# A change to a kernel

A Trainium2 kernel in Tile. Each change is traced through the code before it is run; then its result is given, and at the end why.

## The inputs

From the reference program:

~~~python
D_MODEL = 1024
BATCH = 1
SEQ = 256
DEPTH = 2
N_A_LAYERS = DEPTH // 2
N_B_LAYERS = DEPTH - N_A_LAYERS
PLE_DIM = 256
DN_ALPHA = (2.0 * DEPTH) ** 0.25
DN_BETA = (8.0 * DEPTH) ** -0.25
NORM_EPS = 1e-5
ML_HEADS = 8
ML_QK_DIM = D_MODEL // (2 * ML_HEADS)
ML_V_DIM = D_MODEL // ML_HEADS
ML_CHUNK = 64
ML_Q_END = ML_HEADS * ML_QK_DIM
ML_K_END = 2 * ML_HEADS * ML_QK_DIM
ML_V_END = ML_K_END + ML_HEADS * ML_V_DIM
ML_I_END = ML_V_END + ML_HEADS
ML_F_END = ML_I_END + ML_HEADS
ML_IN_COLS = ML_F_END + D_MODEL
MLA_HEADS = 8
MLA_NOPE_DIM = 128
MLA_ROPE_DIM = 64
MLA_V_DIM = 128
MLA_KV_RANK = 256
MLA_Q_RANK = 384
ROPE_THETA = 10000.0
ATTN_BLOCK = 128
PEER_HEADS = 8
PEER_N_KEYS = 128
PEER_N_EXPERTS = PEER_N_KEYS * PEER_N_KEYS
PEER_KEY_DIM = 256
PEER_HALF = PEER_KEY_DIM // 2
PEER_TOPK = 16
PEER_BLOCK = 128
DEPTH_2 = 1
RET_HEADS = 4
RET_QK_DIM = 128
RET_V_DIM = 256
RET_CHUNK = 128
RET_QK_W = RET_HEADS * RET_QK_DIM
RET_V_W = RET_HEADS * RET_V_DIM
def setup_inputs(seed=0):
    out = dict(first_inputs(seed))
    for name, value in second_inputs(seed + 1).items():
        if name != "x":
            out[name + "_2"] = value
    return out
def setup_inputs(seed=0):
    import zlib
    import numpy as np
    out = dict(_drawn_inputs(seed))
    spreads = {}
    factors = {'kv_norm_g': 4.924, 'b_q_norm_g': 6.532, 'na_rel_bias_2': 8.0, 'ffn2_post_norm_2': 3.654}
    for name, (base, spread) in spreads.items():
        noise = np.random.default_rng([zlib.crc32(name.encode()), seed]).standard_normal(out[name].shape)
        drawn = base * np.exp(spread * noise) if base else spread * noise
        out[name] = __import__('jax').numpy.asarray(drawn.astype(out[name].dtype))
    for name, factor in factors.items():
        out[name] = (out[name] * factor).astype(out[name].dtype)
    return out
~~~

## The kernel

This version passes the check below. Parts that the changes do not touch are left out, as marked.

~~~python
import math
from contextlib import ExitStack
import numpy as np
import concourse.bass as bass
import concourse.tile as tile
from concourse import mybir
F32 = mybir.dt.float32
F32R = mybir.dt.float32r
F16 = mybir.dt.float16
I32 = mybir.dt.int32
U32 = mybir.dt.uint32
AF = mybir.ActivationFunctionType
ALU = mybir.AluOpType
AX = mybir.AxisListType.X
PSUM = bass.MemoryType.PSUM
P = 128
D = 1024
S = 256
NT = S // P
KC = D // P
DEPTH = 2
ALPHA = (2.0 * DEPTH) ** 0.25
LN_EPS = 1e-5
RMS_EPS = 1e-6
NEG = -1e30
LOWEST = -3.0e38
H8 = 8
TOPK = 16
FF = 2816
UNIT = 1024
PI = math.pi
TAIL = 3
PLE_TAIL = 5
FF_TAIL = 6
PACE = 4
GATE_SCALE = 2.0 ** 15
def t_units(w):
    k, n = w.shape
    a = w.reshape(k // P, P, n // P, P).transpose(2, 1, 0, 3)
    return [u.reshape(P, -1) for u in a]
def n_units(w):
    return list(w.reshape(-1, P, w.shape[1]))
def k_units(w, per):
    k, n = w.shape
    a = w.reshape(k // P // per, per, P, n).transpose(0, 2, 1, 3)
    return [u.reshape(P, -1) for u in a]
def half_split(w, heads, dim):
    a = w.reshape(w.shape[0], heads, 2, dim // 2)
    return a[:, :, 0].reshape(w.shape[0], -1), a[:, :, 1].reshape(w.shape[0], -1)
def units_mlstm(i):
    w = i["a_w_in"][0]
    qk = t_units(w[:, :1024])
    og, wo = n_units(w[:, 2064:3088]), n_units(i["a_w_out"][0])
    v = n_units(w[:, 1024:2048])
    out = v[:ML_GATES] + k_units(w[:, 2048:2064], 8) + v[ML_GATES:] + [qk[0], qk[4]]
    for todo in ML_BESIDE:
        for what, n in todo:
            out += [qk[n], qk[4 + n]] if what == "qk" else [{"og": og, "wo": wo}[what][n]]
    return out + wo[KC - TAIL:] + n_units(i["ple_w_proj"][0])
ML_GATES = 5
ML_BESIDE = (
# ... lines 62 to 65 left out
def units_peer(i, layer):
    out = t_units(i["peer_w_q"][layer])
    u = i["peer_u"][layer].reshape(P, P, KC, P).transpose(0, 3, 2, 1)
    out += [b.reshape(P, -1) for b in u]
    return out + n_units(i["peer_v"][layer]) + n_units(i["ple_w_gate"][layer])
# ... lines 71 to 81 left out
    of = {
        "kn": kn,
        "qr": [q.reshape(3, P, 256).transpose(1, 0, 2).reshape(P, -1) for q in (q1, q2)],
        "qn": [qn[:, :, h].transpose(1, 0, 2).reshape(P, -1) for h in range(4)],
        "v": n_units(v),
        "wo": n_units(i["b_w_out"][0]),
# ... lines 88 to 91 left out
MLA_BESIDE = (
# ... lines 93 to 95 left out
FF_FIRST = 4
def ffn_order():
    nb = FF // P
    order, ready = [], list(range(FF_FIRST))
    for j in range(FF_FIRST, nb):
        order.append(("in", j))
        outs = [o for o in ready if o < nb - FF_TAIL][:2] if j > FF_FIRST else []
        order += [("out", o) for o in outs]
        ready = [o for o in ready if o not in outs] + [j]
    return order + [("out", o) for o in ready if o < nb - FF_TAIL]
def units_ffn(i, n):
    wi, wo = i[f"ffn{n}_w_in_2"][0], i[f"ffn{n}_w_out_2"][0]
    g, u, o = t_units(wi[:, :FF]), t_units(wi[:, FF:]), n_units(wo)
    c = FF_FIRST * P
    out = n_units(np.concatenate([wi[:, :c], wi[:, FF:FF + c]], 1))
    for what, j in ffn_order():
        out += [g[j], u[j]] if what == "in" else [o[j]]
    return out + o[-FF_TAIL:]
def units_mix(i):
    w = i["w_mix_in_2"][0]
    c = np.cumsum([0, 512, 512, 1024, 1024, 512, 512, 512, 1024, 1024])
    rq, rk, rv, rg, nq, nk, nv, g1, g2 = (w[:, c[j]:c[j + 1]] for j in range(9))
    out = n_units(rv)
    t = [t_units(x) for m in (rk, rq) for x in half_split(m, 4, 128)]
    for g in range(2):
        out += [t[0][g], t[1][g], t[2][g], t[3][g]]
    out += n_units(rg) + t_units(nk) + t_units(nq) + k_units(nv, 2)
    out += n_units(g1) + n_units(i["w_ret_out_2"][0]) + n_units(g2)
    return out + n_units(i["w_na_out_2"][0]) + n_units(i["w_mix_out_2"][0])
STAGES = ("mlstm", "peer0", "mla", "peer1", "ffn1", "mix", "ffn2")
def units_of(stage, i):
    if stage[:4] == "peer":
        return units_peer(i, int(stage[4]))
    if stage[:3] == "ffn":
        return units_ffn(i, int(stage[3]))
    return {"mlstm": units_mlstm, "mla": units_mla, "mix": units_mix}[stage](i)
def host_constants():
    f = np.float32
    a = np.arange(P)
    c = {}
    c["ident"] = np.eye(P, dtype=f)
    c["iota"] = np.tile(np.arange(P, dtype=f), (P, 1))
    c["after"] = (a[:, None] > a[None, :]).astype(f)
    c["upto"] = (a[:, None] <= a[None, :]).astype(f)
    c["causal"] = np.where(a[None, :] <= a[:, None], f(0), f(NEG)).astype(f)
    sel = np.zeros((H8, H8, P), f)
    sel[a[:H8], a[:H8]] = 1
    c["sel"] = sel.reshape(H8, H8 * P)
    inv = (np.float32(10000.0) ** (-np.arange(0, 64, 2, dtype=f) / f(64))).astype(f)
    c["inv_freq"] = np.tile(inv, 4)[:, None].copy()
    half = 64
    inv2 = (f(1) / (f(10000.0) ** np.linspace(0.0, 1.0, half, dtype=f))).astype(f)
    ang = (np.arange(S, dtype=f)[:, None] * inv2[None, :]).astype(f)
    c["ret_cos"] = np.tile(np.cos(ang).astype(f).T, (2, 1))
    c["ret_sin"] = np.tile(np.sin(ang).astype(f).T, (2, 1))
    t = np.arange(S, dtype=f)[None, :]
    s = np.arange(S, dtype=f)[:, None]
    c["ret_fwd"] = np.maximum(t - s, 0).astype(f)
    c["ret_bwd"] = np.maximum(s - t, 0).astype(f)
    return c
def na_bias(rel):
    q = np.arange(S)
    row, col = q // 64, q % 64
    ri = row[None, :] - row[:, None] + 7
    ci = np.clip(col[None, :] - col[:, None] + 15, 0, 30)
    start = np.clip(col - 8, 0, 48)
    inside = (col[None, :] >= start[:, None]) & (col[None, :] < start[:, None] + 16)
    flat = np.concatenate([rel.reshape(H8, -1), np.full((H8, 1), NEG, rel.dtype)], 1)
    at = np.where(inside, ri * 31 + ci, 15 * 31)
    return np.ascontiguousarray(flat[:, at])
class Ring:
    def __init__(self, size, new):
        self.size, self.new, self.units = size, new, []
class Stream:
    def __init__(self, k, pool, tag, size, widths, src, raw=3, parts=3):
        self.pool = pool
        self.k, self.tag, self.size, self.widths, self.src = k, tag, size, widths, src
        self.n, self.i, self.loaded, self.done, self.oldest = len(widths), 0, 0, 0, 0
        self.raw, self.ahead = raw, parts
        self.raws, self.parts = {}, {}
        self.on_pool, self.on_dma = set(), set()
        self.rings = [Ring(parts, lambda i: [self.tile(i, x, F32R, parts) for x in ("hi", "lo")])]
        self.start, self.until = 0, 0
    def tile(self, i, what, dt, bufs):
        return self.pool.tile([P, self.size], dt, tag=self.tag + what, name=f"{self.tag}{what}{i}", bufs=bufs)
    def extend(self, ring, until):
        self.rings = [self.rings[0], ring]
        self.start, self.until = self.i, until
        self.tail_at(until)
    def tail_at(self, i):
        self.on_pool.update(range(i, i + 2))
    def target(self):
        if self.i < self.until:
            return min(self.i + self.ahead + min((self.i - self.start) // PACE, self.rings[1].size), self.until + self.ahead)
        return self.i + self.ahead
    def load(self, i):
        t = self.tile(i, "raw", F32, self.raw)
        w = self.widths[i]
        self.k.nc.sync.dma_start(out=t[:, :w], in_=self.src[i, :, :w])
        self.raws[i] = t
    def ring(self, i):
        rings = self.rings[:1]
        if i < self.until:
            size = self.rings[1].size
            left = self.until - 1 - i
            if left < size:
                rings = self.rings[1:]
            elif left >= TAIL:
                rings = self.rings[::1 if left // size % 2 else -1]
        for r in rings:
            if len(r.units) < r.size or r.units[-r.size] < self.oldest:
                return r
    def prep(self, i, ring):
        k, w = self.k, self.widths[i]
        t = self.raws.pop(i)
        ring.units.append(i)
        hi, lo = ring.new(i)
        if i in self.on_dma:
            k.nc.scalar.mul(lo[:, :w], t[:, :w], -1.0)
            k.nc.scalar.copy(hi[:, :w], t[:, :w])
            k.nc.gpsimd.dma_start(out=lo[:, :w], in_=self.src[i, :, :w], accum_op=ALU.add)
        else:
            k.split(t[:, :w], hi[:, :w], lo[:, :w], pool=i in self.on_pool)
        self.parts[i] = (hi[:, :w], lo[:, :w])
    def fill(self):
        while self.done < min(self.n, self.target()):
            ring = self.ring(self.done)
            if ring is None:
                break
            self.load_ahead()
            self.prep(self.done, ring)
            self.done += 1
        self.load_ahead()
    def load_ahead(self):
        while self.loaded < min(self.n, self.done + self.raw):
            self.load(self.loaded)
            self.loaded += 1
    def next(self, hold=False):
        if not hold:
            self.oldest = self.i
        self.fill()
        self.i += 1
        return self.parts.pop(self.i - 1)
    def release(self):
        self.oldest += 1
        self.fill()
class Keys(Stream):
    def __init__(self, k, pool, layer, room):
        super().__init__(k, pool, "k", P, [P] * 16, None)
        self.room = room
        for i in range(0, 16, 4):
            c = slice(16 * layer + i, 16 * layer + i + 4)
            k.nc.scalar.dma_start(out=room[:, i:i + 4], in_=k.a["keys"][c].rearrange("i p n -> p i n"))
    def load(self, i):
        self.raws[i] = self.room[:, i]
class Net:
    def __init__(self, tc, ctx, ins, widths, out):
        self.tc, self.nc, self.a, self.out = tc, tc.nc, ins, out
        self.n = 0
        self.late = []
        self.gp = ctx.enter_context(tc.tile_pool(name="gp", bufs=1))
        self.dp = ctx.enter_context(tc.tile_pool(name="dp", bufs=1, space=bass.MemoryType.DRAM))
        self.pp = ctx.enter_context(tc.tile_pool(name="pp", bufs=1, space=PSUM))
        nc = self.nc
        self.w = Stream(self, ctx.enter_context(tc.tile_pool(name="wp", bufs=1)), "w", UNIT, sum(widths, []), ins["wst"])
        self.until = 0
        self.x = [self.gp.tile([P, D], F32, tag=f"x{i}", name=f"x{i}") for i in range(NT)]
        self.ident = self.gp.tile([P, P], F32, tag="ident", name="ident")
        self.mhalf = self.gp.tile([P, 16], F32, tag="mhalf", name="mhalf")
        nc.vector.memset(self.mhalf, -0.5)
        self.scratch = self.gp.tile([P, 1], F32, tag="scratch", name="scratch")
    def start(self, first, gain):
        nc = self.nc
        with self.tc.tile_pool(name="start", bufs=1) as pool:
            nc.scalar.copy(self.mhalf[:, :1], self.mhalf[:, 1:2])
            self.w.load_ahead()
            t = self.t(pool, [P, KC, S], "xTin")
            for k in range(0, KC, 2):
                nc.scalar.dma_start(out=t[:, k:k + 2], in_=self.a["xT"][:, k:k + 2])
# ... lines 275 to 282 left out
            else:
                self.load_x()
                g = self.bcast(pool, gain, D, "preg")
                for ti in range(NT):
                    self.pre_rms(pool, ti, g)()
            if first != STAGES[0]:
                if gain is None:
                    self.load_x()
    def expect(self, func):
        self.tc.keep_in_program_order(self.nc.scalar.activation(self.scratch, self.mhalf[:, :1], func))
    def more(self, pool, tail=TAIL, until=None):
        new = lambda i: [self.t(pool, [P, UNIT], f"more{x}", F32R, bufs=tail) for x in ("hi", "lo")]
        self.w.extend(Ring(tail, new), until or self.until)
    def in_order(self):
        return self.tc.manual_schedule(engines={mybir.EngineType.DVE})
    def load_x(self):
        for i in range(NT):
            self.load(self.x[i], self.a["x"][i * P:(i + 1) * P, :], self.nc.sync)
    def nm(self, s):
        self.n += 1
        return f"{s}_{self.n}"
    def t(self, pool, shape, tag, dt=F32, bufs=1):
        return pool.tile(shape, dt, tag=tag, name=self.nm(tag), bufs=bufs)
    def ps(self):
        return self.pp.tile([P, 512], F32, tag="ps", name=self.nm("ps"), bufs=4)
    def ac(self):
        return self.pp.tile([P, 512], F32, tag="acc", name=self.nm("acc"), bufs=4)
    def acc(self):
        return [[self.ac() for _ in range(2)] for _ in range(NT)]
    def load(self, out, in_, queue=None):
        d = (queue or self.nc.scalar).dma_start(out=out, in_=in_)
        if queue is self.nc.sync:
            self.tc.keep_in_program_order(d)
    def const(self, name, shape, pool):
        t = pool.tile(shape, F32, tag="c_" + name, name=self.nm("c_" + name), bufs=1)
        self.load(t, self.a[name])
        return t
    def bcast(self, pool, ap, n, tag, queue=None):
        t = self.t(pool, [P, n], tag)
        self.load(t, bass.AP(tensor=ap.tensor, offset=ap.offset, ap=[[0, P], [1, n]]), queue)
        return t
    def split(self, src, hi, lo, pool=False):
        self.nc.scalar.copy(hi, src)
        (self.nc.gpsimd if pool else self.nc.vector).tensor_tensor(lo, src, hi.bitcast(F32), op=ALU.subtract)
    def mm(self, ps, a, b, start, stop):
        mm = self.nc.tensor.matmul
        mm(ps, a[0], b[0], start=start, stop=False)
        mm(ps, a[0], b[1], start=False, stop=False)
        mm(ps, a[1], b[0], start=False, stop=stop)
    def new_xT(self, pool=None, tag="xT", chunks=KC, bufs=1):
        pool = pool or self.gp
        t = self.t(pool, [P, 2, chunks, S], tag, F32R, bufs=bufs)
        return t[:, 0], t[:, 1]
    def transpose_split(self, src, xT, ti, c0, n):
        nc = self.nc
        for g in range(0, n, 4):
            m = min(4, n - g)
            ps = self.ps()
            for j in range(m):
                nc.tensor.transpose(ps[:, j * P:(j + 1) * P], src[:, (g + j) * P:(g + j + 1) * P], self.ident)
            v = ps[:, :m * P].rearrange("p (c t) -> p c t", c=m)
            hi = xT[0][:, c0 + g:c0 + g + m, ti * P:(ti + 1) * P]
            lo = xT[1][:, c0 + g:c0 + g + m, ti * P:(ti + 1) * P]
            self.split(v, hi, lo)
    def rstd(self, pool, var, n, eps, more=None):
        t = self.t(pool, [P, n], "rstd", bufs=4)
        if more is None:
            self.nc.vector.tensor_scalar_add(t, var, float(eps))
        else:
            self.nc.vector.tensor_scalar(t, var, more, float(eps), op0=ALU.add, op1=ALU.add)
        self.nc.gpsimd.tensor_tensor(t, t, self.mhalf[:, :n], op=ALU.pow)
        return t
    def cols(self, ps, xT, unit, nk=KC):
        w = [u.rearrange("p (k c) -> p k c", k=nk) for u in unit]
        for k in range(nk):
            self.mm(ps[:, :S], (w[0][:, k], w[1][:, k]), (xT[0][:, k], xT[1][:, k]), k == 0, k == nk - 1)
    def cols_late(self, ps, xT, unit):
        mm = self.nc.tensor.matmul
        w = [u.rearrange("p (k c) -> p k c", k=KC) for u in unit]
        steps = [(0, k, part) for k in range(KC) for part in range(2)] + [(1, k, 0) for k in range(KC)]
        for n, (of, k, part) in enumerate(steps):
            mm(ps[:, :S], w[of][:, k], xT[part][:, k], start=n == 0, stop=n == len(steps) - 1)
    def rows(self, xT, nk=KC, done=None, before=False, then=None):
        acc = self.acc()
        n = nk - self.w.rings[1].size if done else nk
        if done:
            self.w.tail_at(self.w.i + nk)
        if before:
# ... lines 371 to 373 left out
        for k in range(TAIL if before else 0, n):
            self.rows_k(acc, xT, k, self.w.next(), k == 0, k == nk - 1)
        if done:
            self.rows_tail(acc, [(xT, k) for k in range(n, nk)], n == 0, done)
        return acc
    def rows_tail(self, acc, parts, start, done):
        n = len(parts)
        ws = [self.w.next(hold=j > 0) for j in range(n)]
        for ti in range(NT):
            steps = done(ti, acc[ti])
            for h in range(2):
                for j, (xT, k) in enumerate(parts):
                    self.rows_k(acc, xT, k, ws[j], start and j == 0, j == n - 1, (ti,), (h,))
                next(steps)
            if ti:
                self.late.pop(0)()
            self.late.append(next(steps))
        for _ in range(n):
            self.w.release()
    def flush(self):
        while self.late:
            self.late.pop(0)()
    def rows_head(self, acc, xT):
        ws = [self.w.next(hold=k > 0) for k in range(TAIL)]
        for ti in range(NT):
            if ti:
                self.flush()
            for k in range(TAIL):
                self.rows_k(acc, xT, k, ws[k], k == 0, False, (ti,))
                if ti == NT - 1:
                    self.w.release()
    def rows_k(self, acc, xT, k, w, start, stop, tiles=range(NT), halves=range(2)):
        mm = self.nc.tensor.matmul
        for ti in tiles:
            hi, lo = (x[:, k, ti * P:(ti + 1) * P] for x in xT)
            for a, b, first, last in ((hi, 0, start, False), (hi, 1, False, False), (lo, 0, False, stop)):
                for h in halves:
                    mm(acc[ti][h], a, w[b][:, h * 512:(h + 1) * 512], start=first, stop=last)
    def halves(self, t):
        return [t[:, :512], t[:, 512:]]
    def to_xT(self, ti, src):
        if ti == 0:
            self.xT = self.new_xT()
        for h, s in enumerate(self.halves(src)):
            self.transpose_split(s, self.xT, ti, 4 * h, 4)
    def layer_norm(self, pool, gb):
        nc = self.nc
        g, b = (self.halves(t) for t in gb)
        def done(ti, acc):
            x = self.x[ti]
            st = self.t(pool, [P, 2, 6], "lnst", bufs=2)
            for h, xh in enumerate(self.halves(x)):
                nc.vector.scalar_tensor_tensor(xh, xh, ALPHA, acc[h], op0=ALU.mult, op1=ALU.add)
                nc.vector.bn_stats(st[:, h], xh)
                yield
# ... lines 429 to 433 left out
            for h, xh in enumerate(self.halves(x)):
                nc.vector.scalar_tensor_tensor(xh, xh, r, b[h], op0=ALU.mult, op1=ALU.add)
            yield lambda: self.to_xT(ti, x)
        return done
    def pre_rms(self, pool, ti, g):
        nc = self.nc
        y = self.t(pool, [P, D], "rmsy", bufs=2)
        ms = self.t(pool, [P, 2], "rms2", bufs=4)
        for h, xh in enumerate(self.halves(self.x[ti])):
            nc.scalar.activation(self.halves(y)[h], xh, AF.Square, scale=1.0 / 32, accum_out=ms[:, h:h + 1])
        r = self.rstd(pool, ms[:, 0:1], 1, RMS_EPS, ms[:, 1:2])
        for h, xh in enumerate(self.halves(self.x[ti])):
            nc.vector.scalar_tensor_tensor(self.halves(y)[h], xh, r, self.halves(g)[h], op0=ALU.mult, op1=ALU.mult)
        return lambda: self.to_xT(ti, y)
    def post_rms(self, pool, g, factor, pre):
        nc = self.nc
        def done(ti, acc):
            x = self.x[ti]
            y = self.t(pool, [P, D], "posty", bufs=2)
# ... lines 453 to 469 left out
        new = lambda: self.t(pool, [P, n], self.nm("ls"))
# ... lines 471 to 485 left out
    def mlstm(self, gain):
        nc, v, tc = self.nc, self.nc.vector, self.tc
        mm = nc.tensor.matmul
        with tc.tile_pool(name="ml", bufs=1) as pool, self.in_order():
# ... lines 490 to 492 left out
            def values(ks):
                for k in ks:
                    self.rows_k(acc, self.xT, k, self.w.next(), k == 0, k == KC - 1)
# ... lines 496 to 508 left out
            values(range(ML_GATES, ML_GATES + 1))
            def rounded(src, shape, tag):
                t = self.t(pool, shape, tag, F32R)
                nc.scalar.copy(t, src)
                return t
            uptor = rounded(upto, [P, P], "uptor")
# ... lines 515 to 533 left out
            def keep_values():
                for ti in range(NT):
                    for h in range(2):
                        c = slice(h * 512, (h + 1) * 512)
                        self.split(acc[ti][h], vh[:, 0, ti, c], vh[:, 1, ti, c])
            def pair(j, between=None):
                for dst, scale in ((qT, 1.0), (kT, 0.125)):
                    ps = self.ps()
                    self.cols(ps, self.xT, self.w.next())
                    if between:
                        between()
                        between = None
                    nc.scalar.mul(dst[:, 0, j], ps[:, :S], scale)
                    v.scalar_tensor_tensor(dst[:, 1, j], ps[:, :S], scale, dst[:, 0, j].bitcast(F32), op0=ALU.mult, op1=ALU.subtract)
            pair(0, keep_values)
# ... lines 549 to 555 left out
            B = self.t(pool, [P, NT + 1, H8], "B")
            v.tensor_copy(B, ps[:, :24].rearrange("p (a b) -> p a b", a=NT + 1))
            B, own = B[:, :NT], B[:, ::2]
            spans = (slice(0, P), slice(P, P + S))
            at = self.t(pool, [H8, 384], "at")
            ps = self.ps()
            for n, (m, rc) in enumerate(((uptor, 0), (afterr, 0), (uptor, 1))):
                c = slice(n * P, (n + 1) * P)
                for part in range(2):
                    mm(ps[:H8, c], lfr[:, part, rc * 8:(rc + 1) * 8], m, start=part == 0, stop=part == 1)
                v.tensor_tensor(at[:, c], zT[:8, rc * P:(rc + 1) * P], ps[:H8, c], op=ALU.add if n == 1 else ALU.subtract)
            aT = self.t(pool, [H8, 2, 384], "aT", F32R)
            self.split(at, aT[:, 0], aT[:, 1])
# ... lines 569 to 571 left out
            def small(tag, n=NT):
                return self.t(pool, [P, n], tag, bufs=8)
            def s_decay(h):
# ... lines 575 to 579 left out
                for ti in range(NT):
                    v.tensor_reduce(m[:, ti:ti + 1], pd[:, spans[ti]], axis=AX, op=ALU.max)
                v.tensor_tensor(m, m, own[:, :, h], op=ALU.add)
                v.tensor_tensor(m, m, B[:, :, h], op=ALU.max)
                v.tensor_tensor(bias, own[:, :, h], m, op=ALU.subtract)
                wt = self.t(pool, [P, 384], "wt", bufs=4)
                for ti in range(NT):
# ... lines 587 to 608 left out
            def s_turn(h):
                wt, inv = st[h]
                ps = self.ps()
                for j in range(3):
                    nc.tensor.transpose(ps[:, j * P:(j + 1) * P], wt[:, j * P:(j + 1) * P], self.ident)
                PT = self.t(pool, [P, 2, 3 * P], "PT", F32R, bufs=3)
                self.split(ps[:, :3 * P], PT[:, 0], PT[:, 1])
                st[h] = PT, inv
# ... lines 617 to 638 left out
            def s_norm(h):
                y, r, inv = st[h]
                v.tensor_tensor(r, r, inv, op=ALU.mult)
                for ti in range(NT):
                    v.scalar_tensor_tensor(y[:, ti], y[:, ti], r[:, ti:ti + 1], gog[:, ti, h * P:(h + 1) * P], op0=ALU.mult, op1=ALU.mult)
            def s_keep(h):
                y, r, inv = st.pop(h)
                ps = self.ps()
                for ti in range(NT):
                    nc.tensor.transpose(ps[:, ti * P:(ti + 1) * P], y[:, ti], self.ident)
                self.split(ps[:, :S], hT[0][:, h], hT[1][:, h])
            acc = {}
            def beside(what, n):
# ... lines 652 to 656 left out
                xT = self.xT if what == "og" else hT
                self.rows_k(acc[what], xT, n, self.w.next(), n == 0, what == "og" and n == KC - 1)
                if what == "og" and n == KC - 1:
                    for ti in range(NT):
                        for h in range(2):
                            c = slice(h * 512, (h + 1) * 512)
                            nc.scalar.activation(gog[:, ti, c], acc[what][ti][h], AF.Sigmoid)
                    for ti in range(NT):
                        (nc.gpsimd if ti else v).tensor_tensor(gog[:, ti], gog[:, ti], hng, op=ALU.mult)
            stages = [lambda h: None, s_decay, s_scores, s_turn, s_out, s_norm, s_keep]
            self.w.on_pool.update(range(self.w.i + 12, self.w.i + 40))
            for step, todo in enumerate(ML_BESIDE):
                todo = list(todo)
# ... lines 670 to 675 left out
                if step == 10:
                    pT = self.split_pT(pool, pT)
                if step == 3:
                    gb = [self.bcast(pool, self.a[n][0, 0], D, n, queue=nc.sync) for n in ("ln_g", "ln_b")]
                for s in reversed(range(len(stages))):
                    if 0 <= step - s < H8:
                        stages[s](step - s)
                    if todo and s < 5:
                        beside(*todo.pop(0))
            self.rows_tail(acc["wo"], [(hT, k) for k in range(KC - TAIL, KC)], False, self.layer_norm(pool, gb))
            self.proj(pT)
    def topk16(self, rest, vals, idx, src):
        v, n = self.nc.vector, src.shape[-1]
        c = n / 960 + 0.07
        v.max(vals[:, :8], src)
        yield c
        v.max_index(idx[:, :8], vals[:, :8], src)
        yield c
        v.match_replace(rest[:, :n], vals[:, :8], src, LOWEST)
        yield c
        v.max(vals[:, 8:], rest[:, :n])
        yield c
        v.max_index(idx[:, 8:], vals[:, 8:], rest[:, :n])
        yield c
    def peer(self, layer, gain):
        nc, v, tc = self.nc, self.nc.vector, self.tc
        mm = nc.tensor.matmul
        with tc.tile_pool(name="pr", bufs=1) as pool:
            big = self.t(pool, [P, P, S], "big")
            front = ExitStack()
            proj = [self.room(big, n) for n in (10, 11)]
            for ti in range(NT):
                for h in range(2):
                    nc.scalar.copy(self.halves(proj[ti])[h], self.projected[ti][h])
            spill = []
            ip = front.enter_context(tc.tile_pool(name="ix", bufs=1))
            idx = [self.t(ip, [P, S], f"idx{n}", F16) for n in range(2)]
            gT = self.t(ip, [P, 2, S], "gT", F16)
            inner = ExitStack()
            tk = inner.enter_context(tc.tile_pool(name="tk", bufs=1))
            keys = Keys(self, tk, layer, big[:, 48:56].rearrange("p b t -> p (b t)").rearrange("p (i n) -> p i n", i=16))
            iota = self.t(tk, [P, P], "iota")
            nc.scalar.dma_start(out=iota, in_=self.a["iota"])
            ready = [0]
            steps = self.select(tk, big, ready, idx, gT, iota)
            self.w.on_dma.update(range(self.w.i + 16 + 1, self.w.i + 16 + P, 2))
            sc = self.scores_of(big)
            st = {}
            def s_query(hc):
                ps = self.ps()
                self.cols(ps, self.xT, self.w.next())
                q = self.t(tk, [P, 2, S], "q", F32R, bufs=2)
                self.split(ps[:, :S], q[:, 0], q[:, 1])
                spend(steps, 0.4)
                st[hc] = q, keys.next()
            def s_score(hc):
                q, w = st.pop(hc)
                ps = self.ps()
                for ti in range(NT):
                    c = slice(ti * P, (ti + 1) * P)
                    self.mm(ps[:, c], (q[:, 0, c], q[:, 1, c]), w, True, True)
                nc.scalar.copy(sc[:, :, hc], ps[:, :S].rearrange("p (i n) -> p i n", i=NT))
                ready[0] = hc + 1
                spend(steps, 0.5)
            now, late = {"last": None, "start": None}, []
            def block(b):
                ps = self.pp.tile([P, 512], F32, tag="acc", name=self.nm("ub"), bufs=4)
                self.cols_late(ps, self.xT, self.w.next())
                gates, start = now["gates"], now["start"]
                if start is not None:
                    gates.upto(b - 1, Gates.STEPS / (P - 2 - start))
                elif spend(steps, 1.8):
                    inner.close()
                    gates.pool = inner.enter_context(tc.tile_pool(name="gt", bufs=1))
                    now["start"] = b
                if b == P - 2:
                    gates.rest(b - 1)
                self.joins(late)
                if now["last"]:
                    self.activate(big, gates, late, *now["last"])
                now["last"] = b, ps
            def s_first(i):
                s_query(i) if i < 16 else block(i - 16)
            waits = self.x + proj
            def s_second(i):
                if i < 16:
                    s_score(i)
                if 1 <= i <= 4:
                    spill.append(self.spill(waits[i - 1]))
                if i == 8:
                    now["gates"] = Gates(self, big, idx, gT, iota)
            with self.in_order():
                skew([s_first, lambda i: None, s_second], 18)
                for b in range(2, P):
                    block(b)
            gates = now["gates"]
            WB = 4
            W = {0: [self.t(self.gp, [P, WB, S], f"x{p}", F32R) for p in range(2)]}
# ... lines 774 to 779 left out
            vp = front.enter_context(tc.tile_pool(name="vp", bufs=1))
            self.more(vp, 1, self.until - KC)
            acc = self.acc()
            Ws = self.t(self.gp, [P, 2, 2, WB, S], "xT", F32R)
            n = P // WB
            def s_split(g):
                W[g] = [Ws[:, g % 2, p] for p in range(2)]
                self.split(big[:, g * WB:(g + 1) * WB], *W[g])
            def s_out(g):
                for j in range(WB):
                    b = g * WB + j
                    self.rows_k(acc, W[g], j, self.w.next(), b == 0, b == P - 1)
            for g in range(n - 1):
                s_split(g + 1)
                s_out(g)
                if g == 2:
                    gb = [self.bcast(vp, self.a[x][layer, 1], D, x, nc.gpsimd) for x in ("ln_g", "ln_b")]
                    self.x = [self.gp.tile([P, D], F32, tag=f"x{i}", name=self.nm("x")) for i in range(NT)]
                    for ti in range(NT):
                        nc.gpsimd.dma_start(out=self.x[ti], in_=spill[ti])
            parts = [(W[n - 1], j) for j in range(WB)]
            for j in range(WB - TAIL):
# ... lines 802 to 805 left out
    def spill(self, t):
        out = self.dp.tile([P, D], F32, tag=self.nm("sp"), name=self.nm("sp"))
        self.nc.sync.dma_start(out=out, in_=t)
        return out
    def room(self, big, n):
        return big[:, 4 * n:4 * n + 4].rearrange("p b t -> p (b t)")
    def proj(self, pT):
        acc = self.acc()
        ws = [self.w.next(hold=k > 0) for k in range(2)]
        for ti in range(NT):
            for k in range(2):
                self.rows_k(acc, pT, k, ws[k], k == 0, k == 1, (ti,))
        self.flush()
        self.w.release()
        self.projected = acc
    def load_pT(self, pool, layer):
        src = self.t(pool, [P, 2, S], "pin")
        self.load(src, self.a["pT"][layer], self.nc.sync)
        return src
    def split_pT(self, pool, src):
        pT = self.new_xT(pool, "pT", 2)
        self.tc.keep_in_program_order(self.nc.scalar.copy(pT[0], src))
        self.nc.vector.tensor_tensor(pT[1], src, pT[0].bitcast(F32), op=ALU.subtract)
        return pT
    def scores_of(self, big):
        return big[:, P - 16:, :].rearrange("p b t -> p (b t)").rearrange("p (i h n) -> p i h n", i=NT, h=16)
    def activate(self, big, gates, late, b, ps):
        nc = self.nc
        t0 = gates.tokens if gates else 0
        if t0:
            y = self.t(gates.pool, [P, S], "gl", bufs=2)
            nc.scalar.activation(y[:, :t0], ps[:, :t0], AF.Gelu)
            late.append((big[:, b, :t0], y[:, :t0]))
        if t0 < S:
            nc.scalar.activation(big[:, b, t0:], ps[:, t0:S], AF.Gelu)
    def joins(self, late):
        while late:
            dst, y = late.pop()
            self.nc.vector.tensor_tensor(dst, y, dst, op=ALU.mult)
    def select(self, tk, big, ready, idx, gT, iota):
# ... lines 846 to 853 left out
        for h in range(H8):
            while ready[0] < 2 * h + 2:
                yield None
            for ti in range(NT):
# ... lines 858 to 863 left out
                v.tensor_tensor(cand, vals[:, 0].unsqueeze(2).to_broadcast([P, 16, 16]),
                                vals[:, 1].unsqueeze(1).to_broadcast([P, 16, 16]), op=ALU.add)
                yield 0.4
                yield from self.topk16(rest, tv[:, ti, h], tp[:, ti, h], cand.rearrange("p a b -> p (a b)"))
        for ti in range(NT):
# ... lines 869 to 873 left out
            for c in range(2):
# ... lines 875 to 889 left out
                for h in range(0, H8, 4):
                    v.tensor_reduce(o[:, h:h + 4], hits[:, h:h + 4], axis=AX, op=ALU.add)
                    yield 1.1
            z = self.t(tk, [P, H8], "z8")
            v.tensor_reduce(z, e, axis=AX, op=ALU.add)
            v.reciprocal(z, z)
            v.tensor_tensor(e, e, z.unsqueeze(2).to_broadcast([P, H8, 16]), op=ALU.mult)
# ... lines 897 to 902 left out
            for n in range(2):
                nc.scalar.copy(idx[n][:, c], ps[:, n * P:(n + 1) * P])
            nc.scalar.mul(gT[:, 0, c], ps[:, 2 * P:3 * P], GATE_SCALE)
            v.scalar_tensor_tensor(gT[:, 1, c], ps[:, 2 * P:3 * P], GATE_SCALE, gT[:, 0, c], op0=ALU.mult, op1=ALU.subtract)
            yield 0.8
    def ple(self, gain, proj):
        nc, v = self.nc, self.nc.vector
        with self.tc.tile_pool(name="ple", bufs=1) as pool:
# ... lines 911 to 913 left out
            def loads():
                nonlocal pre
                for ti in range(NT):
                    nc.sync.dma_start(out=pp[ti], in_=proj[ti])
                if gain is not None:
                    pre = self.bcast(pool, gain, D, "preg", nc.sync)
            def done(ti, acc):
                sg = self.t(pool, [P, D], "sg", bufs=2)
                x = self.x[ti]
                for h, s in enumerate(self.halves(sg)):
                    nc.scalar.activation(s, acc[h], AF.Sigmoid)
                    v.tensor_tensor(s, s, self.halves(pp[ti])[h], op=ALU.mult)
                    v.tensor_tensor(self.halves(x)[h], self.halves(x)[h], s, op=ALU.add)
                    yield
                yield self.pre_rms(pool, ti, pre) if pre is not None else (lambda: self.to_xT(ti, x))
            self.rows(self.xT, KC, done, True, loads)
    def rope_tables(self, pool):
        nc, v = self.nc, self.nc.vector
# ... lines 932 to 945 left out
        c3 = float(np.float32(2 * PI - c1 - c2))
        v.scalar_tensor_tensor(r, kk, -c1, ang, op0=ALU.mult, op1=ALU.add)
        v.scalar_tensor_tensor(r, kk, -c2, r, op0=ALU.mult, op1=ALU.add)
        v.scalar_tensor_tensor(r, kk, -c3, r, op0=ALU.mult, op1=ALU.add)
        lim = 3.1415925
        v.tensor_scalar(r, r, lim, -lim, op0=ALU.min, op1=ALU.max)
        v.tensor_scalar_mul(ab, r, -1.0)
        v.tensor_tensor(ab, ab, r, op=ALU.max)
        v.tensor_scalar(ab, ab, -1.0, PI / 2, op0=ALU.mult, op1=ALU.add)
        yield
        nc.scalar.activation(sin, r, AF.Sin)
        nc.scalar.activation(cos, ab, AF.Sin)
        yield
    def rotate(self, pool, p1, p2, cos, sin, o1, o2):
        v = self.nc.vector
        a, b, c, d = (self.t(pool, [P, S], f"rot{n}", bufs=2) for n in range(4))
        v.tensor_tensor(a, p1, cos, op=ALU.mult)
        v.tensor_tensor(b, p2, sin, op=ALU.mult)
        v.tensor_tensor(a, a, b, op=ALU.subtract)
        v.tensor_tensor(c, p1, sin, op=ALU.mult)
        v.tensor_tensor(d, p2, cos, op=ALU.mult)
        v.tensor_tensor(c, c, d, op=ALU.add)
        self.split(a, *o1)
        self.split(c, *o2)
    def softmax(self, pool, tiles):
        nc, v = self.nc, self.nc.vector
        mx, sm = (self.t(pool, [P, NT], x, bufs=4) for x in ("smx", "ssm"))
        for i, s in enumerate(tiles):
            v.tensor_reduce(mx[:, i:i + 1], s, axis=AX, op=ALU.max, negate=True)
            nc.scalar.activation(s, s, AF.Exp, bias=mx[:, i:i + 1], accum_out=sm[:, i:i + 1])
        v.reciprocal(sm, sm)
        for i, s in enumerate(tiles):
            v.tensor_scalar_mul(s, s, sm[:, i:i + 1])
    def mla(self, gain):
        nc, v, tc = self.nc, self.nc.vector, self.tc
        with tc.tile_pool(name="mla", bufs=1) as pool:
            self.more(pool)
            inner = ExitStack()
            early = inner.enter_context(tc.tile_pool(name="early", bufs=1))
# ... lines 985 to 992 left out
                def part(u, unit, ti):
                    w = [x.rearrange("p (k c) -> p k c", k=per) for x in unit]
                    c = slice(ti * P, (ti + 1) * P)
                    for j in range(per):
                        k = u * per + j
                        self.mm(ps[ti][:, :n], (xT[0][:, k, c], xT[1][:, k, c]), (w[0][:, j], w[1][:, j]), k == 0, k == KC - 1)
# ... lines 999 to 1038 left out
            def up(out, h, nk, xT, w, j, ps=None):
                ps = ps or self.ps()
                for k in range(nk):
                    self.mm(ps[:, :S], (w[0][:, k, j], w[1][:, k, j]), (xT[0][:, k], xT[1][:, k]), k == 0, k == nk - 1)
                if out is not None:
                    self.split(ps[:, :S], out[:, 0, h], out[:, 1, h])
                return ps[:, :S]
# ... lines 1046 to 1072 left out
            late = inner.enter_context(tc.tile_pool(name="late", bufs=1))
# ... lines 1074 to 1093 left out
            def s_soft(h):
                self.softmax(late, [st[h][:, c] for c in spans])
            def s_turn(h):
                s = st[h]
                ps = self.ps()
                for j in range(3):
                    nc.tensor.transpose(ps[:, j * P:(j + 1) * P], s[:, j * P:(j + 1) * P], self.ident)
                PT = self.t(late, [P, 2, 3 * P], "PT", F32R, bufs=3)
                self.split(ps[:, :3 * P], PT[:, 0], PT[:, 1])
                st[h] = PT
            def s_out(h):
                PT = st.pop(h)
                po = self.ps()
                hc = slice(h * P, (h + 1) * P)
                self.mm(po[:, :S], (vh[:, 0, 0, hc], vh[:, 1, 0, hc]), (PT[:, 0, :S], PT[:, 1, :S]), True, False)
                self.mm(po[:, P:S], (vh[:, 0, 1, hc], vh[:, 1, 1, hc]), (PT[:, 0, S:], PT[:, 1, S:]), False, True)
                self.split(po[:, :S], oT[0][:, h], oT[1][:, h])
# ... lines 1111 to 1128 left out
    def ffn(self, n, gain):
        nc, v, tc = self.nc, self.nc.vector, self.tc
        with tc.tile_pool(name="ffn", bufs=1) as pool:
            self.more(pool, FF_TAIL)
            hT = {}
            def s_in(j):
                pg, pu = self.ps(), self.ps()
                for p in (pg, pu):
                    self.cols(p, self.xT, self.w.next())
                sl = self.t(pool, [P, S], "sl", bufs=2)
                nc.scalar.activation(sl, pg[:, :S], AF.Silu)
                v.tensor_tensor(sl, pu[:, :S], sl, op=ALU.mult)
                t = self.new_xT(pool, "hT", 1, FF_TAIL + 1)
                self.split(sl, t[0][:, 0], t[1][:, 0])
                hT[j] = t, 0
            def s_first(acc):
                t = self.new_xT(pool, "hT4", FF_FIRST)
                for ti in range(NT):
                    sl = self.t(pool, [P, FF_FIRST * P], "sl4", bufs=2)
                    nc.scalar.activation(sl, acc[ti][0], AF.Silu)
                    v.tensor_tensor(sl, acc[ti][1], sl, op=ALU.mult)
                    self.transpose_split(sl, t, ti, 0, FF_FIRST)
                hT.update({j: (t, j) for j in range(FF_FIRST)})
# ... lines 1152 to 1165 left out
    def mix(self, gain):
        nc, v, tc = self.nc, self.nc.vector, self.tc
        with tc.tile_pool(name="mix", bufs=1) as pool:
            self.more(pool)
            y = self.t(pool, [P, NT, D], "ret_y")
            nqk = self.t(pool, [P, 2, 2, 4, S], "nqk", F32R)
            with tc.tile_pool(name="ret", bufs=1) as rp:
                self.retention(rp, y, nqk)
            post = self.bcast(pool, self.a["mix_post_norm_2"], D, "postg", nc.gpsimd)
            pre = self.bcast(pool, gain, D, "preg", nc.gpsimd) if gain is not None else None
            with tc.tile_pool(name="na", bufs=1) as np_:
                self.neighborhood(np_, y, nqk, self.post_rms(pool, post, 1.0, pre))
    def retention(self, pool, y, nqk):
# ... lines 1179 to 1223 left out
        def s_scores(h):
            pb = slice(64 * (h % 2), 64 * (h % 2) + 64)
            f = self.t(pool, [P, NT, S], "stf", bufs=2)
            for si in range(NT):
                c = slice(si * P, (si + 1) * P)
                ps = self.ps()
                for half in range(2):
                    self.mm(ps[:, :S], [rT[pb, 0, h // 2, half, p, c] for p in range(2)], [rT[pb, 1, h // 2, half, p] for p in range(2)], half == 0, half == 1)
                v.scalar_tensor_tensor(f[:, si], ps[:, :S], scale, dec[:, h, si * S:(si + 1) * S], op0=ALU.mult, op1=ALU.mult)
            ST = self.t(pool, [P, 2, NT, S], "ST", F32R, bufs=2)
            self.split(f, ST[:, 0], ST[:, 1])
            st[h] = ST
        def s_out(h):
            ST = st.pop(h)
# ... lines 1238 to 1251 left out
        def s_beside(h):
            for j in (2 * h, 2 * h + 1):
                ps = self.ac()
                self.cols(ps, xT, self.w.next())
                m, c = divmod(j, 4)
                self.split(ps[:, :S], nqk[:, m, 0, c], nqk[:, m, 1, c])
        skew([s_scores, s_beside, s_out], 4)
    def neighborhood(self, pool, y, nqk, done):
# ... lines 1260 to 1264 left out
        def load_bias(h):
            if h < H8:
                bias[h] = self.t(pool, [P, NT, S], "nb", bufs=3)
                self.load(bias[h], self.a["na_bias"][h].rearrange("(i p) k -> p i k", p=P), nc.gpsimd)
        load_bias(0)
        load_bias(1)
        ps = [self.ac() for _ in range(NT)]
# ... lines 1272 to 1301 left out
        def s_scores(h):
            load_bias(h + 2)
            pb = slice(64 * (h % 2), 64 * (h % 2) + 64)
            s = self.t(pool, [P, NT, S], "ns", bufs=4)
            ps = self.ps()
            for ti in range(NT):
                c = slice(ti * P, (ti + 1) * P)
                self.mm(ps[:, ti * S:(ti + 1) * S], [qT[pb, p, h // 2, c] for p in range(2)], [kT[pb, p, h // 2] for p in range(2)], True, True)
            flat = lambda t: t.rearrange("p i k -> p (i k)")
            v.scalar_tensor_tensor(flat(s), ps, 0.125, flat(bias.pop(h)), op0=ALU.mult, op1=ALU.add)
            st[h] = s
        def s_soft(h):
            self.softmax(pool, [st[h][:, ti] for ti in range(NT)])
        def s_turn(h):
            s = st[h]
            ps = self.ps()
            for si in range(NT):
                for ti in range(NT):
                    nc.tensor.transpose(ps[:, (si * 2 + ti) * P:(si * 2 + ti + 1) * P], s[:, ti, si * P:(si + 1) * P], self.ident)
            PT = self.t(pool, [P, 2, 512], "nPT", F32R, bufs=3)
            self.split(ps, PT[:, 0], PT[:, 1])
            st[h] = PT
        def s_out(h):
            PT = st.pop(h)
            po = self.ps()
            pair, half = slice(h // 2 * P, (h // 2 + 1) * P), slice(64 * (h % 2), 64 * (h % 2) + 64)
            for si in range(NT):
                self.mm(po[:, :S], (vh[:, 0, si, pair], vh[:, 1, si, pair]), [PT[:, p, si * S:(si + 1) * S] for p in range(2)], si == 0, si == 1)
            self.split(po[half, :S], oT[0][half, h // 2], oT[1][half, h // 2])
# ... lines 1331 to 1340 left out
        def merge(ti, acc):
            for h in range(2):
                c = slice(h * 512, (h + 1) * 512)
                v.tensor_tensor(sg[:, ti, c], sg[:, ti, c], acc[h], op=ALU.mult)
                v.tensor_tensor(merged[:, ti, c], merged[:, ti, c], sg[:, ti, c], op=ALU.add)
                yield
            yield lambda: self.transpose_split(merged[:, ti], mT, ti, 0, KC)
        self.rows(oT, 4, merge)
        self.rows(mT, KC, done, True)
def skew(stages, n):
    for step in range(n + len(stages) - 1):
        for s in reversed(range(len(stages))):
            if 0 <= step - s < n:
                stages[s](step - s)
class Gates:
    TB = 8
    TJ = 4
    MADE = S // TB
    GROUPS = S // TJ
    STEPS = GROUPS + 3
    def __init__(self, k, big, idx, g, iota):
        self.k, self.big, self.idx, self.g = k, big, idx, g
        x0 = k.t(k.gp, [P, self.TB // 2 + 1, P, 2], "x0", F16)
        self.iota, self.q = x0[:, self.TB // 2], x0[:, :self.TB // 2]
        k.nc.scalar.copy(self.iota, iota.unsqueeze(2).to_broadcast([P, P, 2]))
        self.pool = None
        self.tokens, self.n, self.owed = 0, 0, 0.0
        self.made, self.ps = {}, {}
    def make(self, m):
        k, tt, n = self.k, self.k.nc.vector.tensor_tensor, self.TB // 2
        t = slice(m * self.TB, (m + 1) * self.TB)
        hot = k.t(self.pool, [P, 3, n, P, 2], "hot", F16, bufs=2)
        iota = self.iota.unsqueeze(1).to_broadcast([P, n, P, 2])
        on = lambda x: x[:, t].rearrange("p (a b) -> p a b", a=n).unsqueeze(2).to_broadcast([P, n, P, 2])
        tt(hot[:, 0], iota, on(self.idx[1]), op=ALU.is_equal)
        tt(self.q, iota, on(self.idx[0]), op=ALU.is_equal)
        for p in range(2):
            tt(hot[:, 1 + p], self.q, on(self.g[:, p]), op=ALU.mult)
        self.made[m] = hot
    def product(self, g):
        k, mm = self.k, self.k.nc.tensor.matmul
        hot = self.made[g * self.TJ // self.TB]
        ps = k.ps()
        for j in range(self.TJ):
            m, odd = divmod((g * self.TJ + j) % self.TB, 2)
            for p in range(2):
                mm(ps[:, j * P:(j + 1) * P], hot[:, 0, m, :, odd], hot[:, 1 + p, m, :, odd], start=p == 0, stop=p == 1)
        self.ps[g] = ps
    def join(self, g, blocks, done):
        nc, TJ = self.k.nc, self.TJ
        t = slice(g * TJ, (g + 1) * TJ)
        ps = self.ps[g].rearrange("p (t b) -> p b t", t=TJ)
        dst = self.big[:, :blocks, t] if done else self.big[:, blocks:, t]
        if done and blocks:
            nc.vector.scalar_tensor_tensor(dst, ps[:, :blocks], 1.0 / GATE_SCALE, dst, op0=ALU.mult, op1=ALU.mult)
        if not done:
            if blocks < P:
                nc.scalar.mul(dst, ps[:, blocks:], 1.0 / GATE_SCALE)
            self.tokens = (g + 1) * TJ
            self.ps.pop(g)
# ... lines 1401 to 1415 left out
    def upto(self, blocks, rate):
        self.owed += rate
        while self.owed >= 1:
            self.step(blocks)
            self.owed -= 1
    def rest(self, blocks):
        while self.tokens < S:
            self.step(blocks)
def spend(steps, budget):
    while budget > 0:
        c = next(steps, False)
        if c is False:
            return True
        if c is None:
            return False
        budget -= c
    return False
def emit(tc, ctx, ins, widths, out, stages=STAGES):
    net = Net(tc, ctx, ins, widths, out)
    gains = [ins[f"{s}_pre_norm_2"] if s in ("ffn1", "mix", "ffn2") else None for s in (*stages, None)]
# ... lines 1436 to 1449 left out
    units = [units_of(s, i) for s in stages]
    widths = [[u.shape[1] for u in us] for us in units]
    units = sum(units, [])
# ... lines 1453 to 1473 left out
def kernel(**inputs):
    import concourse.bacc as bacc
    from concourse.bass_utils import run_bass_kernel_spmd
    arrays, widths = host_arrays(inputs)
    nc = bacc.Bacc("TRN2", target_bir_lowering=False, num_devices=1)
    ins = {n: nc.dram_tensor(f"in_{n}", a.shape, mybir.dt.from_np(a.dtype), kind="ExternalInput").ap() for n, a in arrays.items()}
    out = nc.dram_tensor("out_0_dram", (S, D), F32, kind="ExternalOutput").ap()
    with tile.TileContext(nc) as tc, ExitStack() as ctx:
        emit(tc, ctx, ins, widths, out)
    r = run_bass_kernel_spmd(nc, [{f"in_{n}": a for n, a in arrays.items()}], core_ids=[0])
    return r.results[0]["out_0_dram"].reshape(1, S, D)
~~~

## The check

Each version is built for the chip and then run in the instruction-level simulator with its race detector on. The run must end, and the outputs must be finite and agree with the reference within bounds. A version can fail by a data race, a semaphore race, a deadlock, NaN or inf, wrong values, a read of memory that it has not written, or a refusal by the build. The simulator fills memory that was never written with NaN and refuses most reads of bytes that still belong to an earlier tile. Tile gives a tile its slot at its first write; tiles of one tag take their slots in the order in which the code first writes them, while other ready work may be reordered; a deadlock over slots is found when the kernel is built.

## Change 1, to the kernel above

~~~diff
--- before.py
+++ after.py
@@ -176,15 +176,20 @@
         self.on_pool, self.on_dma = set(), set()
         self.rings = [Ring(parts, lambda i: [self.tile(i, x, F32R, parts) for x in ("hi", "lo")])]
         self.start, self.until = 0, 0
+        self.spare, self.spared = None, range(0)
     def tile(self, i, what, dt, bufs):
         return self.pool.tile([P, self.size], dt, tag=self.tag + what, name=f"{self.tag}{what}{i}", bufs=bufs)
     def extend(self, ring, until):
         self.rings = [self.rings[0], ring]
         self.start, self.until = self.i, until
         self.tail_at(until)
+    def lend(self, ring, units):
+        self.spare, self.spared = ring, units
     def tail_at(self, i):
         self.on_pool.update(range(i, i + 2))
     def target(self):
+        if self.i + self.ahead in self.spared:
+            return self.i + self.ahead + 1
         if self.i < self.until:
             return min(self.i + self.ahead + min((self.i - self.start) // PACE, self.rings[1].size), self.until + self.ahead)
         return self.i + self.ahead
@@ -195,7 +200,9 @@
         self.raws[i] = t
     def ring(self, i):
         rings = self.rings[:1]
-        if i < self.until:
+        if i in self.spared:
+            rings = rings + [self.spare]
+        elif i < self.until:
             size = self.rings[1].size
             left = self.until - 1 - i
             if left < size:
@@ -718,7 +725,10 @@
             nc.scalar.dma_start(out=iota, in_=self.a["iota"])
             ready = [0]
             steps = self.select(tk, big, ready, idx, gT, iota)
-            self.w.on_dma.update(range(self.w.i + 16 + 1, self.w.i + 16 + P, 2))
+            self.w.on_dma.update(range(self.w.i + 16 + 1, self.w.i + 16 + P, 3))
+            first = self.w.i + 16; print("FIRST",first, self.w.i, self.w.done)
+            lent = lambda i: [self.t(self.gp, [P, UNIT], f"x{n}", F32R) for n in range(2)]
+            self.w.lend(Ring(1, lent), range(first, first + P - 8))
             sc = self.scores_of(big)
             st = {}
             def s_query(hc):
~~~

### Trace

1. The diff, hunk by hunk.
- `Stream.__init__` adds `self.spare, self.spared = None, range(0)`.
- `lend(ring, units)` stores a ring and a range of unit indices.
- `target()` returns `self.i + self.ahead + 1` when `self.i + self.ahead` is in `spared`.
- `ring(i)` gives `rings[:1] + [spare]` for a spared unit; the `until` branch becomes an `elif`.
- `peer`: `on_dma` gets step 3 instead of 2; a `print` is added; `lent` makes two `[P, UNIT]` F32R tiles in `gp` with tags `x0` and `x1`, `bufs=1`; `lend(Ring(1, lent), range(first, first + P - 8))` is called.

2. Default state. With `spared = range(0)` no index is a member, so the other stages before the first `peer` run as they did. After `peer`, `spared` still holds indices already consumed, so later stages are not touched either. This closes.

3. Shapes and space. A lent tile is 1024 × 4 = 4096 bytes per partition. The tags `x0` and `x1` already hold `self.x[i]` of `[P, D]` F32, also 4096 bytes, and a slot is sized to the largest tile of its tag. No byte is added. The widths of the `peer_u` units are KC·P = 1024, so `hi[:, :w]` fits. Does the F32R dtype matter? `W = {0: [self.t(self.gp, [P, WB, S], f"x{p}", F32R) ...` already puts F32R tiles of 4·256·4 = 4096 bytes there. Closed.

4. `on_dma` with step 3. The units become first+1, first+4, and so on. For those, `prep` writes `lo` with -src, `hi` with a copy, and then accumulates src into `lo` by a gpsimd DMA. The Trainium skill ties accumulation during a DMA to the GpSimd queue, which is the queue used. The order of negation and accumulate is a dependency on the tile `lo`. Nothing changes here except which units take this path. Unit `first` itself is not in the set, so it goes through `k.split`.

5. When is the spare ring first used? Let `w0 = self.w.i` at the lend, so `first = w0 + 16`. In the skew, step s runs `s_second(s - 2)` and then `s_first(s)`, and `s_first(s)` for s < 16 calls `self.w.next()` with `self.i = w0 + s`.
- Step 12: `self.i + 3 = w0 + 15 = first - 1`, not spared, so the lookahead is the plain one and `done` ends at first - 1.
- Step 13: `self.i = first - 3` and `self.i + 3 = first` is in `spared`, so the target is `first + 1`. `oldest = first - 3`.
- Prep of first - 1: `units[-3]` is first - 4, less than `oldest`, so the base ring takes it.
- Prep of `first`: `units[-3]` is first - 3, not less than `oldest`. The base ring is refused. `rings + [self.spare]` then offers the spare, whose `len(r.units) < r.size` is 0 < 1. So `lent(first)` is called at step 13.

6. Who owns tag `x0` at step 13? The original `self.x[0]` is spilled by `spill.append(self.spill(waits[i - 1]))` at `s_second(1)`, step 3; its last read in this stage is that DMA. `x1` is spilled at step 4. Both are therefore free after their spills, and the question would close for `x1`. For `x0` there is another user: at `i == 8` of `s_second`, step 10, `now["gates"] = Gates(self, big, idx, gT, iota)` runs. Its constructor has `x0 = k.t(k.gp, [P, self.TB // 2 + 1, P, 2], "x0", F16)`, the same pool, the same tag, `bufs=1`. It writes at once with `k.nc.scalar.copy(self.iota, iota...)`. So the code's order of first writes for `x0` is `self.x[0]`, the Gates tile (step 10), the lent `hi` tile (step 13).

7. How long does the Gates tile live? `self.iota` and `self.q` are both views of it. `make` reads `self.iota` and writes and reads `self.q`, for m from 0 to MADE - 1 = 31. `make` uses `self.pool`, set only when `spend(steps, 1.8)` returns True inside `block`, which is after block 0 has started at step 16 at the earliest. The remaining gate work is spread over the blocks by `gates.upto(...)` and finished by `gates.rest(b - 1)` at b = P - 2. So the last access of the Gates `x0` is emitted many blocks after step 13, and the slot is not released before it.

8. What waits on the lent `hi`? In `prep(first)`, `self.nc.scalar.copy(hi, src)` is its first write and needs the `x0` slot, so it waits for the last `make`. The next line of `split` is `(self.nc.gpsimd if pool else self.nc.vector).tensor_tensor(lo, src, hi.bitcast(F32), op=ALU.subtract)`. It reads `hi`. Is `first` in `on_pool`? The `mlstm` update covers `w.i + 12` to `w.i + 39` from a point before its beside steps. About 32 units of that stage then remain (14 qk, 8 og, 5 + 3 wo, 2 projection), so the range reaches only about the first eight units of `peer0`, short of its unit 16. The printed `tail_at` calls add two units at a time around stage tails. So the subtraction is on the vector engine.

9. Can the vector engine pass it? `with self.in_order(): skew(...)` gives `manual_schedule(engines={mybir.EngineType.DVE})`, so DVE instructions stay in code order. The subtraction is emitted at step 13. All `make` calls are emitted later, in the same `with`, and `tt` in `make` is `nc.vector.tensor_tensor`. The cycle is: the copy into lent `hi` waits for the release of Gates `x0`; the release waits for the last `make`; `make` stands behind the subtraction on DVE; the subtraction waits for the copy.

10. Would the cycle vanish if that subtraction were on gpsimd? Block 0 runs `self.cols_late(ps, self.xT, self.w.next())` on this unit, so its matmuls also need `hi`. The `ub` tiles share tag `acc` and are first written in code order, so block 1 cannot go ahead of block 0. Later blocks' Gelu outputs feed `joins`, which are DVE multiplies in program order before the later `make` calls. The wait closes a second way.

11. Could reordering give lent `x0` the slot before Gates? Tiles of one tag are first written in code order, and the Gates copy at step 10 precedes step 13. That exchange is not available.

12. The remaining place: the `print` reads `self.w.i` and `self.w.done`, both defined; it emits nothing. The steps left out in `Gates.step` and `select` do not alter the cycle, because `make` is the only printed user of `self.q` and it must come after `pool` is set.

13. Weighing. The lent ring's `x0` tile is created while the Gates `x0` tile still has all its uses ahead, and the two share one slot. The cycle holds on every schedule and no earlier fault was found, so the forecast is a deadlock over slots, found when the kernel is built.

Verdict before the run: it deadlocks (chance of passing: 3 in 100).

### Result

The version deadlocked.

~~~text
DeadlockException: Deadlock detected!
Tile x0_330_2342 (needed by I-2344, InstTensorCopy from kernel.py::332) is waiting for a slot of tag 'x0' of pool 'gp' (bufs=1); all of that tag's slots are held by x0_319_2180.
Tile wraw55_2400 (needed by I-2401, InstDMACopy from kernel.py::199) is waiting for a slot of tag 'wraw' of pool 'wp' (bufs=3); all of that tag's slots are held by wraw51_2238, wraw53_2340, wraw54_2346.
Tile ps_341_2479 (needed by I-2480, InstMatmult from kernel.py::336) is waiting for a slot of tag 'ps' of pool 'pp' (bufs=4); all of that tag's slots are held by ps_329_2335, ps_336_2394, ps_338_2431, ps_339_2442.
Tile q_340_2473 (needed by I-2474, InstTensorCopy from kernel.py::332) is waiting for a slot of tag 'q' of pool 'tk' (bufs=2); all of that tag's slots are held by q_332_2372, q_337_2426.
If the tiles on a line above must be live at the same time, raise bufs= for their tag or give some of them another tag.
  line 1491, in kernel: with tile.TileContext(nc) as tc, ExitStack() as ctx:
~~~

## Trying a fix

Steps 6, 7 and 9 found this fault. x0_330_2342 is the lent hi tile, and x0_319_2180, which holds the one slot of tag 'x0', is the Gates tile whose makes come later. A repair must take Gates off that tag; the gt pool has its lifetime.

~~~diff
--- before.py
+++ after.py
@@ -757,5 +757,5 @@
                 elif spend(steps, 1.8):
                     inner.close()
-                    gates.pool = inner.enter_context(tc.tile_pool(name="gt", bufs=1))
+                    gates.begin(inner.enter_context(tc.tile_pool(name="gt", bufs=1)))
                     now["start"] = b
                 if b == P - 2:
@@ -1371,10 +1371,14 @@
     def __init__(self, k, big, idx, g, iota):
         self.k, self.big, self.idx, self.g = k, big, idx, g
-        x0 = k.t(k.gp, [P, self.TB // 2 + 1, P, 2], "x0", F16)
-        self.iota, self.q = x0[:, self.TB // 2], x0[:, :self.TB // 2]
-        k.nc.scalar.copy(self.iota, iota.unsqueeze(2).to_broadcast([P, P, 2]))
         self.pool = None
         self.tokens, self.n, self.owed = 0, 0, 0.0
         self.made, self.ps = {}, {}
+    def begin(self, pool):
+        k, self.pool = self.k, pool
+        raw = k.t(pool, [P, S], "gl", bufs=2)
+        k.nc.scalar.dma_start(out=raw[:, :P], in_=k.a["iota"])
+        self.iota = k.t(pool, [P, P, 2], "giota", F16)
+        self.q = k.t(pool, [P, self.TB // 2, P, 2], "gq", F16)
+        k.nc.scalar.copy(self.iota, raw[:, :P].unsqueeze(2).to_broadcast([P, P, 2]))
     def make(self, m):
         k, tt, n = self.k, self.k.nc.vector.tensor_tensor, self.TB // 2
~~~

Only the spilled x tiles, the lent tiles and the later W tiles now share x0 and x1, so the lent hi no longer waits for a make. The price is 2560 bytes in gt, which grows from 14336 to 16896. With gp, wp, big and ix at 195168 as printed, the total is 212064 of about 212992 bytes. A left-out tile could overflow that; the select pool is unchanged. A pass is likelier than not. Chance of passing: 72 in 100.

The patched version passed the check.

The pass confirms that moving the Gates tiles to `gt` removes the slot cycle and that the space suffices; it does not prove the byte total, and the patched version was not run on a chip. "Only the spilled x tiles, the lent tiles and the later W tiles" omits the reloaded `self.x`. "A repair must take Gates off that tag" is too strict: a lent `hi` tile with a tag and slot of its own would break the same wait, if the space allowed it. The patch cures the fault and keeps the lending, for 2560 bytes and a second `iota` load. The `print` remains.

## Why change 1 failed

A one-slot tag serves its next tile only after the holder's last access, and tiles of one tag are first written in code order, as the check section states of Tile. Before the change, block weights came only from the base ring's own slots. Tag `x0` passed from the spilled x to Gates, and then to `W[0]`, which is first needed after the last `make`.

On a chip. The build stops while the instructions are being ordered, so no program exists and nothing reaches a chip.

The trace in hindsight. Steps 5, 6, 7 and 9 decided it and hold. Step 8 is false in "About 32 units of that stage then remain (14 qk": 1024 columns make 8 qk units, two already taken, so 6 + 8 + 8 + 2 = 24 remain. It is also false that the range reaches "only about the first eight units": with `w.i` likely 11, it covers 23 to 50, all sixteen units 35 to 50. Unit 51 escapes it by one, so its subtraction is on the vector engine as the step concluded. The value 11 rests on left-out lines. The result settles the contested tag and slot; the DVE link is read from the code and not named by the message.

To carry over. When a change borrows a one-slot tag, list every other tile of that tag with its first write and last use, and check whether anything makes the holder's last use wait for the borrower's work, be it an in-order engine's program order or a data or slot dependency.
